# A change to a kernel

A Trainium2 kernel in raw Bass. Each change is traced through the code before it is run; then its result is given, and at the end why.

## The inputs

From the reference program:

~~~python
D_MODEL = 1024
BATCH = 1
SEQ = 256
DEPTH = 1
EPS = 1e-6
A_GROUPS = 8
A_GROUP_DIM = D_MODEL // A_GROUPS
A_WIDTH = A_GROUPS * A_GROUP_DIM
CHUNK = 128
B_HEADS = 8
B_HEAD_DIM = D_MODEL // 16
B_V_DIM = 2 * B_HEAD_DIM
QK_WIDTH = B_HEADS * 2 * B_HEAD_DIM
B_WIDTH = B_HEADS * B_V_DIM
Q_BLOCK = 128
IN_COLS = 2 * A_WIDTH + 2 * QK_WIDTH + B_WIDTH
N_GROUPS = 4
EXPERTS_PER_GROUP = 8
N_EXPERTS = N_GROUPS * EXPERTS_PER_GROUP
TOP_K = 2
D_EXPERT = D_MODEL // 4
MOE_BLOCK = 128
DEPTH_2 = 2
GRID_W = 64
CTX_LEN = 256
HEAD_DIM = 64
ATTN_W = D_MODEL // 2
N_Q_HEADS = ATTN_W // HEAD_DIM
N_KV_HEADS = N_Q_HEADS // 4
Q_PER_KV = N_Q_HEADS // N_KV_HEADS
KV_W = N_KV_HEADS * HEAD_DIM
POOL_W = D_MODEL // 4
POOL_WINDOWS = (2, 4, 8, 16)
N_POOL_GROUPS = len(POOL_WINDOWS)
POOL_GROUP_W = POOL_W // N_POOL_GROUPS
FFT_W = D_MODEL // 4
N_FFT_GROUPS = 4
FFT_GROUP_W = FFT_W // N_FFT_GROUPS
MIX_W = ATTN_W + POOL_W + FFT_W
IN_W = ATTN_W + 2 * KV_W + POOL_W + FFT_W
def setup_inputs(seed=0):
    out = dict(first_inputs(seed))
    for name, value in second_inputs(seed + 1).items():
        if name != "x":
            out[name + "_2"] = value
    return out
def setup_inputs(seed=0):
    import zlib
    import numpy as np
    out = dict(_drawn_inputs(seed))
    spreads = {}
    factors = {'v_norm_g': 14.325,
     'b_s': 8.96,
     'q_norm_g': 4.628,
     'k_norm_g': 3.259,
     'lambda_k1': 8.0,
     'lambda_q2': 8.0,
     'sub_norm_g': 12.29,
     'b_gate': 3.435,
     'b_rg': 31.397,
     'b_re': 17.588,
     'ctx_2': 4.879,
     'ada_b_2': 18.107,
     'q_gain_2': 40.918,
     'k_gain_2': 37.606,
     'pool_scale_2': 28.456,
     'norm2_g': 3.868,
     'c_ctx_2': 3.094,
     'ffn1_w_gu_2': 3.885,
     'ffn1_w_down_2': 3.96,
     'fft_w_2': 3.798,
     'ffn2_w_gu_2': 3.929,
     'ffn2_w_down_2': 3.912}
    for name, (base, spread) in spreads.items():
        noise = np.random.default_rng([zlib.crc32(name.encode()), seed]).standard_normal(out[name].shape)
        drawn = base * np.exp(spread * noise) if base else spread * noise
        out[name] = __import__('jax').numpy.asarray(drawn.astype(out[name].dtype))
    for name, factor in factors.items():
        out[name] = (out[name] * factor).astype(out[name].dtype)
    return out
~~~

## The kernel

This version passes the check below. Parts that the changes do not touch are left out, as marked.

~~~python
import math
from collections import Counter
from contextlib import ExitStack, contextmanager
from concourse import mybir
F32 = mybir.dt.float32
F32R = mybir.dt.float32r
ACT = mybir.ActivationFunctionType
ALU = mybir.AluOpType
AX = mybir.AxisListType.X
P = 128
D = 1024
KT = D // P
S = 256
TB = S // P
EPS = 1e-6
HEADS = 8
LAM_INIT = 0.8 - 0.6
N_GROUPS, PER_GROUP = 4, 8
N_EXPERTS = N_GROUPS * PER_GROUP
FE = D // 4
LAYERS = 2
D_FF = ((8 * D // 3 + 127) // 128) * 128
FT_HALF = D_FF // P // 2
N_MOD = 9
MODT = N_MOD * KT
HD = 64
BIG = 1e30
RAW_SLOTS = 4
HI_SLOTS = 2
CHUNK = 2048
SPLIT = CHUNK
N1, N2, BG, VG, CV, PS, FG, SN, QN, KN, QG2, KG2, N_COLS = 0, 8, 16, 32, 40, 56, 60, 68, 69, 70, 71, 73, 75
IDENT, MEAN_D, MEAN_P, MEAN_HD, ROT, DUP0, DUP1, DFT_C, DFT_S, N_MATS = range(10)
MOE_ORDER = [("w1", 0), ("w3", 0), ("w1", 1), ("w3", 1), ("w2", 0), ("w1", 2), ("w3", 2), ("w2", 1),
             ("w1", 3), ("w3", 3), ("w2", 2), ("w2", 3)]
class Tally:
    def __init__(self, eng):
        self.eng, self.n, self.turn, self.per = eng, Counter(), None, {}
        self.pos = self.used = 0
    def at(self, key, back=0):
        v = self.n[key] - back
        if self.turn is not None and self.per.get(key):
            v = self.turn * self.per[key] + v
        return v
    def next(self, key, by=1):
        self.n[key] += by
        return self.at(key)
    @contextmanager
    def loop(self, turns, per):
        before = Counter(self.n)
        with self.eng.Fori(0, turns) as i:
            self.turn, self.per = i, per
            yield i
        self.turn = None
        grown = {k: v - before[k] for k, v in self.n.items() if v != before[k]}
        assert grown == {k: v for k, v in per.items() if v}, (grown, per)
        for k, v in grown.items():
            self.n[k] += v * (turns - 1)
    def take(self):
        s = self.pos % RAW_SLOTS
        self.pos += 1
        self.next(f"fill{s}")
        return s
    def use(self):
        s = self.used % RAW_SLOTS
        self.used += 1
        return s, self.next(f"used{s}")
def ring_counts(pos, chunks, *kinds):
    out = Counter()
    for i in range(chunks):
        for kind in kinds:
            out[f"{kind}{(pos + i) % RAW_SLOTS}"] += 1
    return out
def build(nc, a, out, comb_rows):
    ctx = ExitStack()
    with ctx:
        def sem(name):
            return ctx.enter_context(nc.semaphore(name))
        base = 16512
        cursor = [base]
        def sb(name, shape, dt=F32):
            n = 4
            for d in shape[1:]:
                n *= d
            h = nc.alloc_sbuf_tensor_at(name, shape, dt, offset=cursor[0])
            cursor[0] += (n + 31) // 32 * 32
            return h
        XC = sb("XC", [P, KT, 2 * S])
        hH, hL = (sb(n, [P, KT, 2 * S], F32R) for n in ("hH", "hL"))
        raw_at = cursor[0]
        RAW = [sb(f"RAW{i}", [P, CHUNK]) for i in range(RAW_SLOTS)]
        LO = [nc.alloc_sbuf_tensor_at(f"LO{i}", [P, CHUNK], F32R, offset=raw_at + 4 * CHUNK * i)
              for i in range(RAW_SLOTS)]
        HI = [sb(f"HI{i}", [P, CHUNK], F32R) for i in range(HI_SLOTS)]
        T = [sb(f"T{i}", [P, 512]) for i in range(6)]
        SQ = T[4:6]
        R = [sb(f"R{i}", [P, 512]) for i in range(2)]
        MATS = sb("MATS", [P, N_MATS, P])
        WR = sb("WR", [P, KT, N_GROUPS + N_EXPERTS])
        BR = sb("BR", [P, N_GROUPS + N_EXPERTS])
        PT = sb("PT", [P, N_COLS])
        ADB = sb("ADB", [P, LAYERS, MODT])
        MOD = sb("MOD", [P, LAYERS, MODT, 2])
        CS = sb("CS", [P, KT, 2])
        GQ = sb("GQ", [P, 2])
        ZERO = sb("ZERO", [P, 512])
        DESC = sb("DESC", [P, N_GROUPS + PER_GROUP])
        SM, SM2 = sb("SM", [P, 32]), sb("SM2", [P, 32])
        union = cursor[0]
        def at(kb, name, shape, dt=F32):
            return nc.alloc_sbuf_tensor_at(name, shape, dt, offset=union + 1024 * kb)
        QK = at(0, "QK", [P, 2 * HEADS, S])
        MH, ML = at(0, "MH", [P, KT, S], F32R), at(8, "ML", [P, KT, S], F32R)
        VB = at(16, "VB", [P, TB, D])
        ZB = at(24, "ZB", [P, KT, S])
        VA = at(32, "VA", [P, TB, D])
        WST = at(40, "WST", [P, KT, P])
        BSB = at(44, "BSB", [P, KT, P])
        YAH, YAL = at(48, "YAH", [P, KT, S], F32R), at(56, "YAL", [P, KT, S], F32R)
        YBH, YBL = at(64, "YBH", [P, KT, S], F32R), at(72, "YBL", [P, KT, S], F32R)
        XS = at(48, "XS", [P, 2, TB, D])
        WS = at(64, "WS", [P, KT, P])
        PA = at(68, "PA", [N_COLS, P])
        PB = at(69, "PB", [MODT, LAYERS, P])
        HF1 = at(72, "HF1", [P, KT, S])
        ND = at(80, "ND", [P, TB, S])
        LV = at(82, "LV", [P, 4, HD])
        CB = at(0, "CB", [P, N_EXPERTS, S])
        HIDH = [at(32 + 4 * i, f"HIDH{i}", [P, 2, S], F32R) for i in range(2)]
        HIDL = [at(34 + 4 * i, f"HIDL{i}", [P, 2, S], F32R) for i in range(2)]
        HF2 = at(40, "HF2", [P, KT, S])
        RT = at(48, "RT", [P, 12, 2 * 36])
        CT = at(52, "CT", [N_EXPERTS, S])
        aH, aL = at(0, "aH", [P, FT_HALF, 2 * S], F32R), at(22, "aL", [P, FT_HALF, 2 * S], F32R)
        HF = at(45, "HF", [P, KT, 2 * S])
        OUTB = at(0, "OUTB", [P, TB, D])
        XH, XL = at(0, "XH", [P, KT, 2 * S], F32R), at(16, "XL", [P, KT, 2 * S], F32R)
        QQ = at(32, "QQ", [P, 5, 2 * S])
        KD = at(42, "KD", [P, 2, 2 * S])
        VD = at(46, "VD", [P, 2 * TB, 2, 2, HD])
        AB = at(58, "AB", [P, 2 * S])
        PF = at(50, "PF", [P, 2 * TB, 2, S])
        POOL = at(61, "POOL", [P, 4, TB, S])
        DFT = at(69, "DFT", [P, 2, TB, S])
        TRIG = at(73, "TRIG", [P, 2, S])
        PWB = at(75, "PWB", [P, LAYERS, 2, P])
        FW = at(77, "FW", [P, LAYERS, 2, S])
        assert union + 1024 * 83 <= nc.sbuf_usable_end, (union + 1024 * 83 - nc.sbuf_usable_end)
        B = [ctx.enter_context(nc.psum_tensor(f"B{i}", [P, 512], F32)) for i in range(8)]
# ... lines 150 to 165 left out
        E = {n: sem(n) for n in names}
        dma_total = Counter()
        def mat(i):
            return MATS[:, i, :]
        def bank2(b):
            return B[b][:].rearrange("p (a n) -> p a n", a=2)
        def pair(x, j):
            return x[:, 2 * j:2 * j + 2, :].rearrange("p a n -> p (a n)")
        def attention_units(l):
            units = [(h, P * i, 0, 2 * S) for h in range(8) for i in range(TB)]
            if l + 1 < LAYERS:
                units += [(h, S + P * i, S, S) for h in range(8) for i in range(TB)]
            return units
        def bc(x, dim, shape):
            return x.unsqueeze(dim).to_broadcast(shape)
        block = ctx.enter_context(nc.Block())
        @block.sync
        def _(sp):
            t = Tally(sp)
            def chunk(first, second, words):
                s = t.take()
                if t.turn is not None or t.n[f"fill{s}"] > 1:
                    sp.wait_ge(slot_used[s], t.at(f"fill{s}", 1))
                h0 = words[0]
                sp.dma_start(RAW[s][:, 0:h0].rearrange("p (k n) -> p k n", n=first.shape[-1]), first)\
                    .then_inc(raw_loaded[s], 16)
                sp.dma_start(RAW[s][:, h0:h0 + words[1]].rearrange("p (k n) -> p k n", n=second.shape[-1]), second)\
                    .then_inc(raw_loaded[s], 16)
            def columns(w, c0):
                v = w.rearrange("(k p) n -> p k n", p=P)
                chunk(v[:, 0:4, c0:c0 + 256], v[:, 4:8, c0:c0 + 256], (1024, 1024))
            def ada(l):
                v = a["ada_w_2"][l].rearrange("(k p) (i n) -> p k i n", p=P, n=256)
                with t.loop(MODT // 8, ring_counts(t.pos, 4, "fill")) as i:
                    for c in range(4):
                        chunk(v[:, 0:4, i * 4 + c, :], v[:, 4:8, i * 4 + c, :], (1024, 1024))
            def ffn(l, gu, down):
                g = a[gu][l].rearrange("(k p) (t h n) -> p k t h n", p=P, t=2, h=2)
                w = a[down][l].rearrange("(h k p) n -> p h k n", p=P, h=2)
                with t.loop(2, ring_counts(t.pos, FT_HALF + KT, "fill")) as half:
                    for j in range(FT_HALF):
                        chunk(g[:, :, 0, half, j * P:(j + 1) * P], g[:, :, 1, half, j * P:(j + 1) * P], (1024, 1024))
                    for m in range(KT):
                        chunk(w[:, half, 0:6, m * P:(m + 1) * P], w[:, half, 6:11, m * P:(m + 1) * P], (768, 640))
                    t.pos += 1
            x_v = a["x"][0].rearrange("(b p) d -> p b d", p=P)
            c_v = a["ctx_2"][0].rearrange("(b p) d -> p b d", p=P)
            sp.dma_start(XS[:, 0], x_v).then_inc(E["x_loaded"], 16)
            sp.dma_start(XS[:, 1], c_v).then_inc(E["x_loaded"], 16)
            sp.dma_start(WS[:], a["w_s"][0].rearrange("g t s -> t g s")).then_inc(E["ws_loaded"], 16)
            for l in range(LAYERS):
# ... lines 217 to 258 left out
            def flat(x):
                while len(x.shape) > 1:
                    x = x.rearrange("a b c -> (a b) c") if len(x.shape) == 3 else x.rearrange("a b -> (a b)")
                return x
# ... lines 263 to 311 left out
        def _(ve):
            t = Tally(ve)
            V = nc.vector
            def link(ins):
                ins.then_inc(E["vec_step"], 1)
                ve.wait_ge(E["vec_step"], t.next("vec_step"))
            def got(name):
                ve.wait_ge(E[name], t.next(name))
            def products():
                s, n = t.use()
                ve.wait_ge(slot_used[s], n)
            def prep(words=CHUNK):
                s = t.take()
                ve.wait_ge(hi_done[s], t.next(f"split{s}"))
                V.tensor_tensor(LO[s][:, :words], RAW[s][:, :words], HI[s % HI_SLOTS][:, :words].bitcast(F32),
                                ALU.subtract).then_inc(lo_done[s], 1)
            def split(hi, lo, x, done):
                link(V.tensor_copy(hi, x))
                V.tensor_tensor(lo, x, hi.bitcast(F32), ALU.subtract).then_inc(E[done], 1)
            def rstd(mean, r):
                V.tensor_scalar(r, mean, EPS, None, ALU.add).then_inc(E["var_ready"], 1)
                got("std_ready")
                link(V.reciprocal(r, r))
            V.memset(ZERO[:], 0.0)
            got("params_done")
            V.tensor_copy(PT[:], B[0][:, 0:N_COLS])
            for l in range(LAYERS):
                ins = V.tensor_copy(ADB[:, l, :], B[0][:, P + l * P:P + l * P + MODT])
            link(ins)
            V.tensor_scalar(GQ[:, 0:1], PT[:, QN:QN + 1], HD ** -0.5, None, ALU.mult)
            V.tensor_scalar(GQ[:, 1:2], PT[:, SN:SN + 1], 1.0 - LAM_INIT, None, ALU.mult).then_inc(E["params_ready"], 1)
            ve.wait_ge(E["misc_loaded"], dma_total["misc"])
            lv = LV[:].rearrange("p (a b) d -> p a b d", b=2)
            prod = T[1][:, 0:2 * HD].rearrange("p (a d) -> p a d", a=2)
            link(V.tensor_tensor(prod, lv[:, :, 0, :], lv[:, :, 1, :], ALU.mult))
            V.tensor_reduce(SM[:, 0:2], prod, AX, ALU.add).then_inc(E["lam_sums"], 1)
            got("lam_exps")
            link(V.tensor_tensor(SM[:, 4:5], SM[:, 3:4], SM[:, 2:3], ALU.subtract))
            link(V.tensor_scalar(SM[:, 5:6], SM[:, 4:5], -LAM_INIT, None, ALU.add))
            neg_lam = SM[:, 5:6]
            for l in range(LAYERS):
                mod = MOD[:, l].rearrange("p (i m) v -> p i m v", m=8)
                bias = ADB[:, l].rearrange("p (i m) -> p i m", m=8)
                with t.loop(MODT // 8, {**ring_counts(t.used, 4, "used"), "mod_read": 0}) as i:
                    for _ in range(3):
                        t.use()
                    products()
                    V.tensor_tensor(mod[:, i, :, :], B[3][:, 0:16].rearrange("p (m v) -> p m v", v=2),
                                    bc(bias[:, i, :], 2, [P, 8, 2]), ALU.add).then_inc(E["mod_read"], 1)
                ve.wait_ge(E["mod_read"], MODT // 8 * (l + 1))
                for k in (1, 4, 7):
                    m = MOD[:, l, k * KT:(k + 1) * KT, :]
                    ins = V.tensor_scalar(m, m, 1.0, None, ALU.add)
                for k in (2, 8):
                    m = MOD[:, l, k * KT:(k + 1) * KT, :]
                    ins = V.tensor_scalar(m, m, 0.5, None, ALU.mult)
                link(ins)
            prep()
            def norm_first(hf, gain):
                got("stats_done")
                rstd(B[0][:, 0:S], R[0][:, :S])
                for k in range(KT):
                    link(V.scalar_tensor_tensor(hf[:, k, :], XC[:, k, 0:S], PT[:, gain + k:gain + k + 1], R[0][:, :S],
                                                ALU.mult, ALU.mult))
                    split(hH[:, k, 0:S], hL[:, k, 0:S], hf[:, k, :], "h_ready")
# ... lines 377 to 387 left out
            SC = [T[0][:, 0:2 * P].rearrange("p (c n) -> p c n", c=2), T[1][:].rearrange("p (c n) -> p c n", c=2)]
            ss = SM[:, 8:24].rearrange("p (b g) -> p b g", b=TB)
            for h in range(HEADS):
                for i in range(TB):
# ... lines 392 to 394 left out
                    for c in range(2):
                        V.scalar_tensor_tensor(SC[i][:, c, :], ND[:, i, 0:nk], 2.0 ** -(h + 1), B[6 * i + c][:, 0:nk],
                                               ALU.mult, ALU.add).then_inc(E["sc_read"], 1)
                        t.next("sc_read")
                    ve.wait_ge(E["sc_read"], t.at("sc_read"))
                    link(V.tensor_reduce(mx, SC[i], AX, ALU.max))
                    V.tensor_scalar(nm, mx, -1.0, None, ALU.mult).then_inc(E["max_ready"], 1)
                prep()
                for i in range(TB):
# ... lines 404 to 410 left out
                if h < 4:
# ... lines 412 to 421 left out
                    else:
# ... lines 423 to 431 left out
                        for g in range(KT):
# ... lines 433 to 438 left out
                            if g % 2:
                                ins.then_inc(E["zb_ready"], 1)
                        ve.wait_ge(E["zb_ready"], KT // 2)
                else:
                    j = h - 4
                    products()
                    V.tensor_tensor(T[2][:], B[4 + h % 2][:], pair(ZB, j), ALU.mult).then_inc(E["ya_ready"], 1)
                    ve.wait_ge(E["ya_ready"], 2 * j + 1)
                    split(pair(YAH, j), pair(YAL, j), T[2][:], "ya_ready")
            for j in range(4):
# ... lines 449 to 452 left out
            for j in range(4):
# ... lines 454 to 458 left out
                for n in range(2):
# ... lines 460 to 462 left out
                    V.tensor_tensor(T[4 + n][:], B[b + 2 + n][:], gates[n][:], ALU.mult).then_inc(E["up_read"], 1)
                ve.wait_ge(E["up_read"], 2 * (j + 1))
                link(V.tensor_tensor(T[4][:], T[4][:], T[5][:], ALU.add))
                split(pair(MH, j), pair(ML, j), T[4][:], "merged_ready")
# ... lines 467 to 473 left out
            NR = N_GROUPS + N_EXPERTS
            def rt(i, *dims):
                n = 1
                for d in dims:
                    n *= d
                x = RT[:, i, 0:TB * n].rearrange("p (b n) -> p b n", b=TB)
                return x.rearrange("p b (g j) -> p b g j", g=dims[0]) if len(dims) == 2 else x
            def last(x, n):
                return x.to_broadcast([P, TB, n])
            logits = rt(0, NR)
            V.tensor_tensor(logits, B[1][:, 0:TB * NR].rearrange("p (b n) -> p b n", b=TB), bc(BR[:], 1, [P, TB, NR]),
                            ALU.add).then_inc(E["logits_read"], 1)
            ve.wait_ge(E["logits_read"], 1)
            gl = logits[:, :, 0:N_GROUPS]
            el = logits[:, :, N_GROUPS:].rearrange("p b (g j) -> p b g j", g=N_GROUPS)
            m, s4, gate, kmax = (SM2[:, 8 + 2 * i:10 + 2 * i].unsqueeze(2) for i in range(4))
            def first_max(x, is_max, n, desc, key):
                link(V.tensor_tensor(key, is_max, bc(desc, 1, [P, TB, n]), ALU.mult))
                link(V.tensor_reduce(kmax, key, AX, ALU.max))
                link(V.tensor_tensor(x, key, last(kmax, n), ALU.is_equal))
            d4, e4, oh4, key4 = rt(1, 4), rt(2, 4), rt(3, 4), rt(4, 4)
            link(V.tensor_reduce(m, gl, AX, ALU.max))
            V.tensor_tensor(d4, gl, last(m, 4), ALU.subtract).then_inc(E["top_ready"], 1)
            ve.wait_ge(E["top_ready"], 1)
            link(V.tensor_scalar(key4, d4, 0.0, None, ALU.is_ge))
            first_max(oh4, key4, 4, DESC[:, 0:N_GROUPS], key4)
# ... lines 500 to 511 left out
            V.tensor_reduce(m, rest, AX, ALU.max).then_inc(E["m2_ready"], 1)
            ve.wait_ge(E["m2_ready"], 1)
            link(V.tensor_tensor(key8, rest, last(m, 8), ALU.is_equal))
            first_max(oh2, key8, 8, DESC[:, N_GROUPS:], key8)
# ... lines 516 to 528 left out
            V.tensor_copy(CT[:], B[2][0:N_EXPERTS, 0:S]).then_inc(E["combT_ready"], 1)
            ve.wait_ge(E["comb_loaded"], 16)
            cb = CB[:].rearrange("p (i e) n -> p i e n", e=4)
            with t.loop(N_EXPERTS // 4, {**ring_counts(t.used, 12, "used", "fill", "split"), "silu_ready": 4, "gated": 4,
                                         "vec_step": 8}) as i:
                for which, e in MOE_ORDER:
# ... lines 535 to 539 left out
                    got("silu_ready")
                    V.tensor_tensor(T[2 + e % 2][:], B[2 * (e % 2) + 1][:], T[e % 2][:], ALU.mult).then_inc(E["gated"], 1)
                    got("gated")
                    x = T[2 + e % 2][:].rearrange("p (f n) -> p f n", f=2)
# ... lines 544 to 551 left out
            def norm(n):
                got("stats_done")
                rstd(B[0][:, 0:n], R[0][:, :n])
                for k in range(KT + 1):
                    if k < KT:
                        V.tensor_tensor(HF[:, k, :n], XC[:, k, :n], R[0][:, :n], ALU.mult).then_inc(E["xn_ready"], 1)
                    if k >= 1:
                        got("hf_ready")
                        split(hH[:, k - 1, :n], hL[:, k - 1, :n], HF[:, k - 1, :n], "h_ready")
            def residual(l, gate, m, b, n):
                for v in range(n // S):
                    x = XC[:, m, v * S:(v + 1) * S]
                    ins = V.scalar_tensor_tensor(x, B[b][:, v * S:(v + 1) * S], MOD[:, l, gate * KT + m, v:v + 1], x,
                                                 ALU.mult, ALU.add)
                ins.then_inc(E["x_ready"], 1)
            def ffn(l, gate, n, lead):
                counts = {**ring_counts(t.used, FT_HALF + KT, "used", "fill", "split"), "silu_ready": FT_HALF,
                          "gated": FT_HALF, "vec_step": FT_HALF}
                with t.loop(2, counts):
                    if not lead:
                        prep()
                    for j in range(FT_HALF):
                        prep(CHUNK if j + 1 < FT_HALF else FT_HALF * P)
                        products()
                        got("silu_ready")
                        V.tensor_tensor(T[2 + j % 2][:, :n], B[2 * (j % 2) + 1][:, :n], T[j % 2][:, :n], ALU.mult)\
                            .then_inc(E["gated"], 1)
                        got("gated")
                        split(aH[:, j, :n], aL[:, j, :n], T[2 + j % 2][:, :n], "hid_ready")
                    for m in range(KT):
                        if m + 1 < KT:
                            prep(FT_HALF * P)
                        else:
                            t.pos += 1
                            if lead:
                                prep()
                        products()
                        residual(l, gate, m, 4 + m % 4, n)
                    t.used += 1
            def mix_split(x, m, p0, np_, c0, n):
                got("mix_hi")
                V.tensor_tensor(XL[p0:p0 + np_, m, c0:c0 + n], x, XH[p0:p0 + np_, m, c0:c0 + n].bitcast(F32),
                                ALU.subtract).then_inc(E["mix_ready"], 1)
            def mixers(l):
# ... lines 596 to 599 left out
                if l == 0:
                    ve.wait_ge(E["mix_consts_loaded"], dma_total["mix"])
                for i in range(6):
                    if i < 5:
# ... lines 604 to 625 left out
                for u in range(len(units) + 2):
                    if u < len(units):
# ... lines 628 to 630 left out
                        link(V.tensor_reduce(mx, B[u % 2][:, :nk], AX, ALU.max))
                        V.tensor_scalar(nm, mx, -(HD ** -0.5), None, ALU.mult).then_inc(E["max_ready"], 1)
                    if 1 <= u <= len(units):
                        h, q0, k0, nk = units[u - 1]
# ... lines 635 to 637 left out
                        e = T[(u - 1) % 2][:, :nk]
                        V.tensor_scalar(e, e, ri, None, ALU.mult).then_inc(E["prob_ready"], 1)
                    if u >= 2:
                        h, q0, k0, nk = units[u - 2]
# ... lines 642 to 664 left out
        def _(act):
            t = Tally(act)
            A = nc.scalar
            def got(name):
                act.wait_ge(E[name], t.next(name))
            def products():
                s, n = t.use()
                act.wait_ge(slot_used[s], n)
            def prep(words=CHUNK):
                s = t.take()
                before = (s + HI_SLOTS) % RAW_SLOTS
                act.wait_ge(raw_loaded[s], t.at(f"fill{s}") * 32)
                if t.n[f"fill{before}"]:
                    act.wait_ge(slot_used[before], t.at(f"fill{before}"))
                A.activation(HI[s % HI_SLOTS][:, :words], RAW[s][:, :words], ACT.Copy).then_inc(hi_done[s], 1)
            def root(r):
                got("var_ready")
                A.activation(r, r, ACT.Sqrt).then_inc(E["std_ready"], 1)
            def squares(n, fresh):
                for k in range(KT):
                    fresh(k)
                    if k >= 2:
                        got("sq_used")
                    A.activation(SQ[k % 2][:, :n], XC[:, k, :n], ACT.Square).then_inc(E["sq_ready"], 1)
                root(R[0][:, :n])
            for j in range(8):
                got("x_done")
                v, c = j // 4, j % 4
                A.activation(XC[:, 2 * c:2 * c + 2, v * S:(v + 1) * S], bank2((j + 1) % 8), ACT.Copy)\
                    .then_inc(E["x_copied"], 1)
            got("params_ready")
            A.activation(CS[:].rearrange("p k v -> p v k"), PT[:, CV:CV + 2 * KT].rearrange("p (v k) -> p v k", v=2),
                         ACT.Silu).then_inc(E["cs_ready"], 1)
            for i in range(2):
                got("ws_done")
                A.activation(WST[:, 4 * i:4 * i + 4, :].rearrange("p g t -> p (g t)"), B[1 + i][:], ACT.Copy)\
                    .then_inc(E["wst_ready"], 1)
            got("lam_sums")
            A.activation(SM[:, 2:4], SM[:, 0:2], ACT.Exp).then_inc(E["lam_exps"], 1)
            for s in range(RAW_SLOTS):
                for kind in ("fill", "used"):
                    t.n[f"{kind}{s}"] += LAYERS * MODT // 2 // RAW_SLOTS
            prep()
            def from_start(k):
                act.wait_ge(E["x_copied"], 8)
            squares(S, from_start)
            for c in range(12):
                prep()
# ... lines 713 to 720 left out
            SC = [T[0][:, 0:2 * P].rearrange("p (c n) -> p c n", c=2), T[1][:].rearrange("p (c n) -> p c n", c=2)]
            def head_out(h):
                got("pv_done")
                A.activation(QK[:, h, :], B[3][:, 0:S], ACT.Copy).then_inc(E["o_ready"], 1)
# ... lines 725 to 769 left out
            def by_pair(k):
                if k % 2 == 0:
                    got("x_ready")
            def by_tile(k):
                got("x_ready")
            squares(S, by_pair)
            def rt(i, n):
                return RT[:, i, 0:TB * n]
# ... lines 778 to 781 left out
            with t.loop(N_EXPERTS // 4, {**ring_counts(t.used, 12, "used", "fill"), "silu_ready": 0, "gated": 4}) as i:
                for which, e in MOE_ORDER:
# ... lines 784 to 790 left out
                    if e >= 2:
                        act.wait_ge(E["gated"], t.at("gated", 1))
                    else:
                        act.wait_ge(E["gated"], t.at("gated", e))
                    A.activation(T[e % 2][:], B[2 * (e % 2)][:], ACT.Silu).then_inc(E["silu_ready"], 1)
            def norm(l, shift, scale, n, fresh):
                squares(n, fresh)
                for k in range(KT):
                    got("xn_ready")
                    for v in range(n // S):
                        h = HF[:, k, v * S:(v + 1) * S]
                        ins = A.activation(h, h, ACT.Identity, bias=MOD[:, l, shift * KT + k, v:v + 1],
                                           scale=MOD[:, l, scale * KT + k, v:v + 1])
                    ins.then_inc(E["hf_ready"], 1)
            def ffn(n, lead):
                counts = {**ring_counts(t.used, FT_HALF + KT, "used", "fill"), "gated": FT_HALF, "gate_done": FT_HALF}
                with t.loop(2, counts):
                    if not lead:
                        prep()
                    for j in range(FT_HALF):
                        prep(CHUNK if j + 1 < FT_HALF else FT_HALF * P)
                        got("gate_done")
                        act.wait_ge(E["gated"], t.at("gated", min(j, 1)))
                        A.activation(T[j % 2][:, :n], B[2 * (j % 2)][:, :n], ACT.Silu).then_inc(E["silu_ready"], 1)
                        t.next("gated")
                        t.use()
                    for m in range(KT):
                        if m + 1 < KT:
                            prep(FT_HALF * P)
                        else:
                            t.pos += 1
                            if lead:
                                prep()
                        t.use()
                    t.used += 1
                t.n["x_ready"] += KT
            def mix_high(x, m, p0, np_, c0, n, **scale):
                A.activation(XH[p0:p0 + np_, m, c0:c0 + n], x, ACT.Copy, **scale).then_inc(E["mix_hi"], 1)
# ... lines 829 to 912 left out
        def _(pe):
# ... lines 914 to 917 left out
            def got(name):
                pe.wait_ge(E[name], t.next(name))
            def claim(b, reader):
                if b in release:
                    name, n = release[b]
                    pe.wait_ge(E[name], n)
                elif t.turn is not None:
                    pe.wait_ge(E[reader], turn_start[reader])
                release[b] = (reader, t.next(reader))
            @contextmanager
            def turns(n, counts, events):
                for name, v in release.values():
                    pe.wait_ge(E[name], v)
                release.clear()
                with t.loop(n, counts) as i:
                    for e in events:
                        turn_start[e] = t.at(e)
                    yield i
                for b, (name, _) in release.items():
                    release[b] = (name, t.n[name])
            def chunk():
                s = t.take()
                pe.wait_ge(lo_done[s], t.next(f"split{s}"))
                return s
            def used(ins, s):
                ins.then_inc(slot_used[s], 1)
            def exact(o, wh, wl, xh, xl, first=True, last=True, **more):
                mm(o, wh, xh, start=first, stop=False, **more)
                mm(o, wh, xl, start=False, stop=False, **more)
                return mm(o, wl, xh, start=False, stop=last, **more)
            def slot(s, **dims):
                v = "p (k n) -> p k n"
                return HI[s % HI_SLOTS][:].rearrange(v, **dims), LO[s][:].rearrange(v, **dims)
            def features(s, col, o, xh, xl, n, wait=None):
                wh, wl = slot(s, k=KT)
                for k in range(KT):
                    if wait:
                        wait(k)
                    ins = exact(o, wh[:, k, col:col + P], wl[:, k, col:col + P], xh[:, k, :n], xl[:, k, :n],
                                k == 0, k == KT - 1)
                return ins
            def tokens(s, block, o, col=0, w=256):
                wh, wl = slot(s, k=KT)
                rows = slice(P * block, P * (block + 1))
                for k in range(KT):
                    ins = exact(o, hH[:, k, rows], hL[:, k, rows], wh[:, k, col:col + w], wl[:, k, col:col + w],
                                k == 0, k == KT - 1)
                return ins
            def mean_of_squares(n, b=0):
                claim(b, "var_ready")
                for k in range(KT):
                    got("sq_ready")
                    ins = mm(B[b][:, :n], mat(MEAN_D), SQ[k % 2][:, :n], start=(k == 0), stop=(k == KT - 1))
                    if k < KT - 2:
                        ins.then_inc(E["sq_used"], 1)
                ins.then_inc(E["stats_done"], 1)
            def stats(m, i, b, n=512):
                claim(b, "var_ready")
                got("sq_ready")
                mm(B[b][:, :n], mat(m), SQ[i % 2][:, :n], start=True, stop=True).then_inc(E["stats_done"], 1)
            def wait_h(k):
                got("h_ready")
            pe.wait_ge(E["mats_loaded"], 16)
            pe.wait_ge(E["rows_loaded"], dma_total["rows"])
            claim(0, "params_ready")
            nc.tensor.transpose(B[0][:, 0:N_COLS], PA[:], mat(IDENT)[0:N_COLS, 0:N_COLS])
            for l in range(LAYERS):
                ins = nc.tensor.transpose(B[0][:, P + l * P:P + l * P + MODT], PB[:, l, :], mat(IDENT)[0:MODT, 0:MODT])
            ins.then_inc(E["params_done"], 1)
            pe.wait_ge(E["x_loaded"], 32)
            for j in range(8):
                v, c = j // 4, j % 4
                b = (j + 1) % 8
                claim(b, "x_copied")
                for m in range(2):
                    for blk in range(TB):
                        ins = nc.tensor.transpose(bank2(b)[:, m, blk * P:(blk + 1) * P],
                                                  XS[:, v, blk, (2 * c + m) * P:(2 * c + m + 1) * P], mat(IDENT))
                ins.then_inc(E["x_done"], 1)
            pe.wait_ge(E["ws_masked"], 1)
            for i in range(2):
                claim(1 + i, "wst_ready")
                for g in range(4):
                    ins = nc.tensor.transpose(B[1 + i][:, g * P:(g + 1) * P], WS[:, 4 * i + g, :], mat(IDENT))
                ins.then_inc(E["ws_done"], 1)
            pe.wait_ge(E["cs_ready"], 1)
            for l in range(LAYERS):
                with turns(MODT // 8, {**ring_counts(t.pos, 4, "fill"), "mod_read": 1}, ["mod_read"]):
                    claim(3, "mod_read")
                    for c in range(4):
                        s = t.take()
                        pe.wait_ge(raw_loaded[s], t.at(f"fill{s}") * 32)
                        w = RAW[s][:].rearrange("p (k n) -> p k n", k=KT)
                        for m in range(2):
                            o = B[3][:, 4 * c + 2 * m:4 * c + 2 * m + 2]
                            for k in range(KT):
                                ins = mm(o, w[:, k, m * P:(m + 1) * P], CS[:, k, :], start=(k == 0), stop=(k == KT - 1))
                        used(ins, s)
            mean_of_squares(S)
            for c in range(12):
                s = chunk()
                b = 4 + c % 2
                claim(b, "sq_ready" if c < 8 else "vb_ready")
                if c < 8:
                    t.n["sq_ready"] -= 1
                    release[b] = ("sq_ready", KT + c + 1)
                    for m in range(2):
                        ins = features(s, m * P, bank2(b)[:, m, :], hH, hL, S, wait_h if c == 0 and m == 0 else None)
                else:
                    for blk in range(TB):
                        ins = tokens(s, blk, bank2(b)[:, blk, :])
                used(ins, s)
                if 1 <= c <= 8:
                    stats(MEAN_HD, c - 1, 2 + (c - 1) % 2)
            pe.wait_ge(E["qk_ready"], 8)
            pe.wait_ge(E["vb_ready"], 4)
            SC = [T[0][:, 0:2 * P].rearrange("p (c n) -> p c n", c=2), T[1][:].rearrange("p (c n) -> p c n", c=2)]
            def head_out(h):
                claim(3, "o_ready")
                got("probT_ready")
                v = VB[:, :, h * P:(h + 1) * P]
                pT = T[3]
                mm(B[3][:, 0:P], v[:, 0, :], pT[:, 0:P], start=True, stop=True)
                mm(B[3][:, P:S], v[:, 0, :], pT[:, P:2 * P], start=True, stop=False)
                mm(B[3][:, P:S], v[:, 1, :], pT[:, 2 * P:3 * P], start=False, stop=True).then_inc(E["pv_done"], 1)
            for h in range(HEADS):
# ... lines 1044 to 1073 left out
                if h == 3:
                    got("va_ready")
                    t.next("var_ready")
                    pe.wait_ge(E["wst_ready"], 2)
                    for g in range(KT):
                        if g % 2 == 0:
# ... lines 1080 to 1088 left out
            for j in range(4):
                b = 4 * (j % 2)
                for n in range(4):
                    s = chunk()
                    claim(b + n, "gate_ready" if n < 2 else "up_read")
                    if j == 0 and n == 2:
                        pe.wait_ge(E["ya_ready"], 8)
                    if j == 0 and n == 3:
                        pe.wait_ge(E["yb_ready"], 4)
                    xh, xl = ((hH, hL), (hH, hL), (YAH, YAL), (YBH, YBL))[n]
                    for m in range(2):
                        ins = features(s, m * P, bank2(b + n)[:, m, :], xh, xl, S)
                    used(ins, s)
            pe.wait_ge(E["merged_ready"], 4)
            for j in range(4):
                s = chunk()
# ... lines 1105 to 1112 left out
            NR = N_GROUPS + N_EXPERTS
# ... lines 1114 to 1124 left out
            zeros = ZERO[:]
            pe.wait_ge(E["mod_read"], 1)
            for b in range(4, 8):
                claim(b, "x_ready")
# ... lines 1129 to 1152 left out
            def ffn(n):
                counts = {**ring_counts(t.pos, FT_HALF + KT, "fill", "split"), "silu_ready": FT_HALF, "gated": FT_HALF,
                          "hid_ready": FT_HALF, "x_ready": KT}
                with turns(2, counts, ["silu_ready", "gated", "x_ready"]):
                    for j in range(FT_HALF):
                        s = chunk()
                        wh, wl = slot(s, k=2 * KT)
                        for which in range(2):
                            b = 2 * (j % 2) + which
                            claim(b, ("silu_ready", "gated")[which])
                            for k in range(KT):
                                ins = exact(B[b][:, :n], wh[:, which * KT + k, :], wl[:, which * KT + k, :], hH[:, k, :n],
                                            hL[:, k, :n], k == 0, k == KT - 1)
                            if which == 0:
                                ins.then_inc(E["gate_done"], 1)
                        used(ins, s)
                    for m in range(KT):
                        s = chunk()
                        b = 4 + m % 4
                        claim(b, "x_ready")
                        wh = HI[s % HI_SLOTS][:, :FT_HALF * P].rearrange("p (k n) -> p k n", n=P)
                        wl = LO[s][:, :FT_HALF * P].rearrange("p (k n) -> p k n", n=P)
                        for k in range(FT_HALF):
                            if m == 0:
                                got("hid_ready")
                            ins = exact(B[b][:, :n], wh[:, k, :], wl[:, k, :], aH[:, k, :n], aL[:, k, :n], k == 0,
                                        k == FT_HALF - 1)
                        used(ins, s)
                    t.pos += 1
            def mixers(l):
# ... lines 1183 to 1203 left out
                for i in range(6):
                    if i < 5:
                        stats(MEAN_HD, i, 2 + i % 2, n if i < 4 else 2 * S)
                    if i >= 1:
                        got("qn_ready")
                        claim(4 + (i - 1) % 2, "q_ready")
                        mm(B[4 + (i - 1) % 2][:, :S], mat(ROT), QQ[:, i - 1, 0:S], start=True, stop=True)\
                            .then_inc(E["rot_done"], 1)
                pe.wait_ge(E["q_ready"], 5 * (l + 1))
                for kv in range(2):
                    claim(6 + kv, "kd_ready")
                    mm(B[6 + kv][:], mat(DUP0 + kv), QQ[:, 4, :], start=True, stop=True).then_inc(E["dup_done"], 1)
                pe.wait_ge(E["pf_ready"], t.n["pf_ready"])
                if l == 0:
                    pe.wait_ge(E["mix_consts_loaded"], dma_total["mix"])
                for p in range(2):
                    for s in range(sets):
# ... lines 1221 to 1225 left out
                        ins.then_inc(E["pool_done"], 1)
                    pe.wait_ge(E["pm_ready"], t.n["pm_ready"])
                    claim(7, "mix_ready")
                    mm(B[7][:, :n], PWB[:, l, p, :], T[4][:, :n], start=True, stop=True).then_inc(E["pwb_done"], 1)
                for p in range(2):
                    for s in range(sets):
# ... lines 1232 to 1236 left out
                        ins.then_inc(E["fftab_done"], 1)
                        pe.wait_ge(E["ab_ready"], t.n["ab_ready"])
                        claim(7, "ft_ready")
                        mm(B[7][:, :S], mat(DFT_C), AB[:, 0:S], start=True, stop=False)
                        mm(B[7][:, :S], mat(DFT_S), AB[:, S:2 * S], start=False, stop=True).then_inc(E["fft_done"], 1)
                pe.wait_ge(E["ft_ready"], t.n["ft_ready"])
                for d in range(2):
                    claim(6 + d, "mix_ready")
                    for p in range(2):
                        ins = mm(B[6 + d][:, :n], FW[:, l, p, d * P:(d + 1) * P], T[2 + p][:, :n], start=(p == 0), stop=(p == 1))
                    ins.then_inc(E["yf_done"], 1)
                pe.wait_ge(E["kd_ready"], t.n["kd_ready"])
                pe.wait_ge(E["v_ready"], l + 1)
                if l == 0:
# ... lines 1251 to 1286 left out
            def norm(n):
                mean_of_squares(n)
                for k in range(KT):
                    got("h_ready")
# ... lines 1291 to 1307 left out
INPUTS = ("x norm1_g w_in v_norm_g w_s b_s q_norm_g k_norm_g lambda_q1 lambda_k1 lambda_q2 lambda_k2 sub_norm_g w_up_a "
# ... lines 1309 to 1353 left out
def kernel(**inputs):
# ... lines 1355 to 1360 left out
    handles = {n[3:]: nc.dram_tensor(n, v.shape, F32, kind="ExternalInput").ap() for n, v in given.items()}
    out = nc.dram_tensor("out", (1, S, D), F32, kind="ExternalOutput").ap()
    comb_rows = nc.dram_tensor("comb_rows", (N_EXPERTS, S), F32, kind="Internal").ap()
# ... lines 1364 to 1367 left out
~~~

## The check

Each version is built for the chip and then run in the instruction-level simulator with its race detector on. The run must end, and the outputs must be finite and agree with the reference within bounds. A version can fail by a data race, a semaphore race, a deadlock, NaN or inf, wrong values, a read of memory that it has not written, or a refusal by the build. The simulator fills memory that was never written with NaN and refuses most reads of bytes that still belong to an earlier tile. The race detector takes semaphore waits and drains, with what follows from them, as order. Queue order serves between TensorE's matmuls and transposes, except in the row-tile case below; on another engine it does not order a compute instruction's write after an earlier compute instruction's read, whatever the distance. It also counts as data races, when nothing orders them, two engines on one PSUM bank and 32-partition quadrant, reads included; two matmuls from different row tiles of one tiling mode into one bank and quadrant; and two Pool instructions in which different Q7 cores both read or both write the same 16 partitions, the cores being counted from each operand's start partition. A wait on an engine's compute instruction covers its earlier compute instructions. Most reads of SBUF or PSUM bytes last written under another tensor's name are refused, padding included.

## Change 1, to the kernel above

~~~diff
--- before.py
+++ after.py
@@ -33,6 +33,7 @@
 IDENT, MEAN_D, MEAN_P, MEAN_HD, ROT, DUP0, DUP1, DFT_C, DFT_S, N_MATS = range(10)
 MOE_ORDER = [("w1", 0), ("w3", 0), ("w1", 1), ("w3", 1), ("w2", 0), ("w1", 2), ("w3", 2), ("w2", 1),
              ("w1", 3), ("w3", 3), ("w2", 2), ("w2", 3)]
+START = {"gated": 1, "mod_read": 1, "silu_ready": 1}
 class Tally:
     def __init__(self, eng):
         self.eng, self.n, self.turn, self.per = eng, Counter(), None, {}
@@ -184,7 +185,7 @@
             t = Tally(sp)
             def chunk(first, second, words):
                 s = t.take()
-                if t.turn is not None or t.n[f"fill{s}"] > 1:
+                if t.n[f"fill{s}"] > 1:
                     sp.wait_ge(slot_used[s], t.at(f"fill{s}", 1))
                 h0 = words[0]
                 sp.dma_start(RAW[s][:, 0:h0].rearrange("p (k n) -> p k n", n=first.shape[-1]), first)\
@@ -196,9 +197,13 @@
                 chunk(v[:, 0:4, c0:c0 + 256], v[:, 4:8, c0:c0 + 256], (1024, 1024))
             def ada(l):
                 v = a["ada_w_2"][l].rearrange("(k p) (i n) -> p k i n", p=P, n=256)
-                with t.loop(MODT // 8, ring_counts(t.pos, 4, "fill")) as i:
+                peeled = 1 if l == 0 else 0
+                for c in range(4 * peeled):
+                    chunk(v[:, 0:4, c, :], v[:, 4:8, c, :], (1024, 1024))
+                with t.loop(MODT // 8 - peeled, ring_counts(t.pos, 4, "fill")) as i:
                     for c in range(4):
-                        chunk(v[:, 0:4, i * 4 + c, :], v[:, 4:8, i * 4 + c, :], (1024, 1024))
+                        at_ = (i + peeled) * 4 + c
+                        chunk(v[:, 0:4, at_, :], v[:, 4:8, at_, :], (1024, 1024))
             def ffn(l, gu, down):
                 g = a[gu][l].rearrange("(k p) (t h n) -> p k t h n", p=P, t=2, h=2)
                 w = a[down][l].rearrange("(h k p) n -> p h k n", p=P, h=2)
@@ -332,7 +337,8 @@
                 V.tensor_scalar(r, mean, EPS, None, ALU.add).then_inc(E["var_ready"], 1)
                 got("std_ready")
                 link(V.reciprocal(r, r))
-            V.memset(ZERO[:], 0.0)
+            V.memset(ZERO[:, 0:256], 0.0).then_inc(E["gated"], START["gated"])
+            V.memset(ZERO[:, 256:512], 0.0).then_inc(E["mod_read"], START["mod_read"])
             got("params_done")
             V.tensor_copy(PT[:], B[0][:, 0:N_COLS])
             for l in range(LAYERS):
@@ -358,7 +364,7 @@
                     products()
                     V.tensor_tensor(mod[:, i, :, :], B[3][:, 0:16].rearrange("p (m v) -> p m v", v=2),
                                     bc(bias[:, i, :], 2, [P, 8, 2]), ALU.add).then_inc(E["mod_read"], 1)
-                ve.wait_ge(E["mod_read"], MODT // 8 * (l + 1))
+                ve.wait_ge(E["mod_read"], START["mod_read"] + MODT // 8 * (l + 1))
                 for k in (1, 4, 7):
                     m = MOD[:, l, k * KT:(k + 1) * KT, :]
                     ins = V.tensor_scalar(m, m, 1.0, None, ALU.add)
@@ -693,8 +699,8 @@
                 A.activation(XC[:, 2 * c:2 * c + 2, v * S:(v + 1) * S], bank2((j + 1) % 8), ACT.Copy)\
                     .then_inc(E["x_copied"], 1)
             got("params_ready")
-            A.activation(CS[:].rearrange("p k v -> p v k"), PT[:, CV:CV + 2 * KT].rearrange("p (v k) -> p v k", v=2),
-                         ACT.Silu).then_inc(E["cs_ready"], 1)
+            for v, done in enumerate(("silu_ready", "cs_ready")):
+                A.activation(CS[:, :, v], PT[:, CV + v * KT:CV + (v + 1) * KT], ACT.Silu).then_inc(E[done], 1)
             for i in range(2):
                 got("ws_done")
                 A.activation(WST[:, 4 * i:4 * i + 4, :].rearrange("p g t -> p (g t)"), B[1 + i][:], ACT.Copy)\
@@ -1000,6 +1006,7 @@
                 for g in range(4):
                     ins = nc.tensor.transpose(B[1 + i][:, g * P:(g + 1) * P], WS[:, 4 * i + g, :], mat(IDENT))
                 ins.then_inc(E["ws_done"], 1)
+            pe.wait_ge(E["silu_ready"], 1)
             pe.wait_ge(E["cs_ready"], 1)
             for l in range(LAYERS):
                 with turns(MODT // 8, {**ring_counts(t.pos, 4, "fill"), "mod_read": 1}, ["mod_read"]):
~~~

### Trace

1. The hunks, in order.
 - Module: new `START = {"gated": 1, "mod_read": 1, "silu_ready": 1}`.
 - Sync `chunk`: the guard loses `t.turn is not None`; touches `slot_used` waits and the RAW slots.
 - Sync `ada`: for l == 0 four chunks are peeled, and the loop makes `MODT // 8 - peeled` turns; touches RAW, `raw_loaded`, and the column index of `ada_w_2`.
 - Vector: the ZERO memset is split in two halves that increment `gated` and `mod_read`.
 - Vector: the wait after the modulation loop becomes `START["mod_read"] + MODT // 8 * (l + 1)`.
 - Scalar: the CS activation is split per v; the first half increments `silu_ready`, the second `cs_ready`.
 - Tensor: new `pe.wait_ge(E["silu_ready"], 1)` before the `cs_ready` wait.

2. Peeled sync loop, l = 0. MODT = 72, so MODT // 8 = 9. The peel calls `chunk` for c = 0..3 with slots 0..3 and `fill{s}` = 1, so no wait is issued and columns 0..3 load. The loop then has 8 turns. Inside, `take` makes n = 2, and `t.at("fill0", 1)` = turn * 1 + 2 - 1 = turn + 1. Turn 0 waits `slot_used[0] >= 1`, the tensor engine's release of the peeled chunk. A middle turn, 4, waits 5 and loads `at_` = 20..23. The last, 7, waits 8 and loads 32..35, the last of the 36 column groups. `grown` is 1 per slot, equal to `ring_counts(t.pos, 4, "fill")`. After the loop n = 2 + 1 * 7 = 9, the old figure. t.pos only matters modulo 4, and 8 is congruent to 4. This part closes at `self.n[k] += v * (turns - 1)`.

3. Does the narrower guard in `chunk` drop a wait anywhere else? For l = 1, `fill0` becomes 10 in the first chunk, which is above 1, and the wait is turn + 9. Every later chunk also has n above 1. The only unguarded fills are the four first ones, which go into RAW slots that nothing has used. The question closes at `if t.n[f"fill{s}"] > 1:`.

4. CS split. `CS[:, :, v]` is [P, 8] with step 2, and `PT[:, CV + v * KT:CV + (v + 1) * KT]` is [P, 8]: columns 40..47 and 48..55. The old rearrangement gave the same map. Both operands are SBUF fp32 and legal for ScalarE. The tensor engine waits `silu_ready >= 1` and `cs_ready >= 1`, so both halves are complete before the modulation matmuls read CS. The later `cs_ready` wait would cover the earlier activation anyway. The data flow closes; the offset left on `silu_ready` is taken up in step 8.

5. ZERO split. Columns 0:256 and 256:512 cover the [P, 512] tile, and the memsets do not overlap. The printed reader is preceded by `pe.wait_ge(E["mod_read"], 1)`, before the `for b in range(4, 8)` part with `zeros = ZERO[:]`. The second memset raises `mod_read` to 1, and a wait on it covers the first memset of the same engine. The bytes of ZERO are ordered for that reader.

6. Are the tallies told of the new starting values? `Tally.__init__` still has `self.eng, self.n, self.turn, self.per = eng, Counter(), None, {}`, so every count starts at 0. START is created by this diff, so no unchanged omitted line can be using it, and the diff names it only in the two memsets and in one vector wait. Three semaphores therefore stand one above what `t.n` believes: `mod_read` from the memset, `gated` from the memset, and `silu_ready` from the CS activation.

7. The tensor engine's use of `mod_read` on bank 3. Before the loop, `turns` waits on what `release` holds and clears it, then sets `turn_start["mod_read"] = t.at("mod_read")` = i * 1 + 0 = i. In the body, `claim(3, "mod_read")` finds bank 3 absent from `release` with `t.turn` set, and so issues `pe.wait_ge(E["mod_read"], i)`.
 - Turn 0 waits 0.
 - Turn 1 waits 1. The read of B[3] from turn 0 is the vector line `V.tensor_tensor(mod[:, i, :, :], B[3][:, 0:16]..., ALU.add).then_inc(E["mod_read"], 1)`. With the memset counted, that read raises the semaphore from 1 to 2. The wait for 1 is already met by the memset.
 - Turn 4 waits 4, while the read of turn 3 brings 5.
 - Turn 8 waits 8, while the read of turn 7 brings 9.
 Each claim is thus one read short of its purpose.
 Does something else order the turn 0 read before the turn 1 write? Turn 1's first matmul waits `raw_loaded[0] >= 64`. The sync engine fills that slot after `slot_used[0] >= 1`, which the tensor engine's own turn 0 matmul raises. The vector's `products()` only waits on `slot_used`; it does not increment it. No increment made by the vector engine after its turn 0 read stands in front of turn 1's matmul. So the `start=True` write into columns 0:2 of B[3] is unordered with the vector read of columns 0:16. The Trainium skill's PSUM page, "PSUM bank collisions raise a hardware error", says the chip neither arbitrates nor stalls such a pair in one bank and quadrant, and asks for a semaphore by bank and quadrant. At the layer boundary, `release[3]` holds 9 after nine turns, while the ninth read brings 10. The wait at the start of layer 1's `turns` is short by one in the same way.

8. The same offset in the MoE loop. The vector engine does `got("silu_ready")` with value 1 on the first expert, already met by the CS activation, and then reads T[0], which the first expert's Silu writes. It next issues the multiply that increments `gated`, and `got("gated")` waits 1, already met by the memset. The following in-place multiply of T[2] therefore has no completion wait on its producer. The Trainium skill's VectorE page, "The DRAIN you can't avoid", says a same-engine read after write is not made safe by the drain. The claims by `silu_ready` and `gated` in the tensor engine and the `gated` waits in the scalar engine are one short too. That read of T[2] is a further data race, met later than step 7. The FFN loops inherit the offset.

9. The vector's own end wait: for l = 0, `START["mod_read"] + 9` = 10, and the memset plus nine adds gives 10. For l = 1 it is 19. That is exact, and it shows that only one waiter was adjusted.

10. Could the finding be a semaphore race or a hang instead? All increments of `mod_read` come from the vector engine, the memset first and then the adds after other waits, so the value that meets each wait is determinate: it is merely too early. No wait asks for more than arrives, because every unadjusted target is lower than the real count, so nothing deadlocks. Peeled fills and slot counts agree by step 2.

11. Ranking. The first fault met is the unordered pair on PSUM bank 3 between the tensor engine's turn 1 of the modulation loop and the vector engine's read of turn 0. The missing order is certain on every schedule, whatever the timing. The T[2] race in the MoE part comes later, and wrong values would only follow if the races went unreported. The forecast is a data race on B[3] in the layer 0 modulation loop.

Verdict before the run: it fails with a data race (chance of passing: 3 in 100).

### Result

The version failed with a data race.

~~~text
PsumBankConflict: PSUM bank conflict (core 0): DVE READ(B3) and the earlier PE WRITE(B3) both use PSUM bank 3, partitions 0-31, and nothing orders them: the earlier instruction is PE instruction #117 and engine DVE is only synchronized with PE instructions through #107.
Prior Instruction I-6486 :  PE Matmult out=[dt.float32@B3_set+2:[[512, 128], [1, 2]]] in=[dt.float32@CS_76_set+2:[[16, 128], [1, 2]], dt.float32@RAW0_52_set+384:[[2048, 128], [1, 128]]] start_tensor_calc=False stop_tensor_calc=False tile_size=(128, 128) tile_position=(0, 0) 
Current Instruction I-1595 : DVE TensorTensor out=[dt.float32@MOD_75_set:R[DVE_tmp_1606][[288, 128], [1, 16]]] in=[dt.float32@B3_set:[[512, 128], [1, 16]], dt.float32@ADB_74_set:R[DVE_tmp_1600][[144, 128], [1, 8], [0, 2]]] op=AluOpType.add  update:S[mod_read]++1
~~~

## Trying a fix

Steps 6 and 7 found this. PE #107 ends turn 0; #117 is turn 1's matmul into B3 columns 2:4, let through by the memset's `mod_read`, while DVE reads B3. Every tally must start from `START`, which also mends step 8's `gated` and `silu_ready` targets.

~~~diff
--- before.py
+++ after.py
@@ -37,5 +37,5 @@
 class Tally:
     def __init__(self, eng):
-        self.eng, self.n, self.turn, self.per = eng, Counter(), None, {}
+        self.eng, self.n, self.turn, self.per = eng, Counter(START), None, {}
         self.pos = self.used = 0
     def at(self, key, back=0):
~~~

Bank 3 claims now wait i + 1 in turn i, and the layer boundary waits 10, exactly the memset plus nine adds. The `gated` and `silu_ready` targets also rise by one, matching their extra increments. Loop growth is a difference, so its assertion is unaffected. The vector's end wait and the ZERO wait use literals that already fit. The remaining risk is a left-out wait with a literal count on one of the three semaphores. Chance of passing: 89 in 100.

The patched version passed the check.

The run confirms that counts begun at `START` give bank 3 its order; the patched version was not run on a chip. The patch cures the fault and gives up no printed part of the change. The `gated` and `silu_ready` offsets went in with it and were not tested alone. "Every tally must" is too wide: the printed sync code counts only `fill`. "i + 1 in turn i" holds for layer 0; layer 1 waits i + 10.

## Why change 1 failed

The deciding rule is that two engines on one PSUM bank and quadrant need a semaphore order, reads included. It is in the check, and the Trainium skill's PSUM page adds that the chip does not arbitrate and that colliding reads can return wrong data, so a chip is exposed too (not run). Before the change only the adds raised `mod_read`, so a wait for i covered the read of turn i - 1.

The trace in hindsight. The forecast was right, and step 7 decided it with its exact waits. Step 8 states its race firmly, but the MoE lines between the loop head and `got("silu_ready")`, the in-place multiply of T[2] after `got("gated")`, and the tensor engine's MoE claims are left out; the race on T[2] is likely and not run. The patched version raises the `silu_ready` and `gated` targets too, so it does not have that offset. The first result settles the bank 3 doubt; its message stops there and settles nothing about step 8.

To carry over. When a change adds an early increment to a semaphore whose count any engine waits on, its own engine included, check that every tally and loop-start value behind such a wait includes it, and recompute the waits that guard each bank or buffer by it.
